# A change to a kernel

A Trainium2 kernel in raw Bass. Each change is traced through the code before it is run; then its result is given, and at the end why.

## The inputs

From the reference program:

~~~python
D_MODEL = 1024
BATCH = 1
SEQ = 1024
DEPTH = 2
DEC_BATCH = 1
DEC_SEQ = 64
PAST_LEN = 256
CHUNK = 64
QUERY_BLOCK = 128
N_EVEN = (DEPTH + 1) // 2
N_ODD = DEPTH // 2
MLA_HEADS = 8
Q_RANK = 384
KV_RANK = 256
NOPE_DIM = 64
ROPE_DIM = 32
V_DIM = 64
ROPE_THETA = 10000.0
MLA_WIDTH = MLA_HEADS * V_DIM
SC_WIDTH = 512
SC_K = 3
MIX_E = MLA_WIDTH + SC_WIDTH
DN_HEADS = 8
DN_DK = 128
DN_DV = 128
DN_CONV = 4
DN_KEY = DN_HEADS * DN_DK
DN_VAL = DN_HEADS * DN_DV
DN_QKV = 2 * DN_KEY + DN_VAL
D_FF = 2816
FF_K = 3
EVEN_IN = Q_RANK + KV_RANK + ROPE_DIM + 3 * SC_WIDTH
E_SPLITS = (Q_RANK, Q_RANK + KV_RANK, Q_RANK + KV_RANK + ROPE_DIM,
            Q_RANK + KV_RANK + ROPE_DIM + SC_WIDTH, Q_RANK + KV_RANK + ROPE_DIM + 2 * SC_WIDTH)
ODD_IN = DN_QKV + DN_VAL + 2 * DN_HEADS
O_SPLITS = (DN_QKV, DN_QKV + DN_VAL, DN_QKV + DN_VAL + DN_HEADS)
ALPHA = (2 * DEPTH) ** 0.25
BETA_INIT = (8 * DEPTH) ** -0.25
NORM_EPS = 1e-6
NEG_INF = -1e30
~~~

The reference program's inputs, by name, type and shape:

~~~text
x_prompt: float32 [1, 1024, 1024]
x_sample: float32 [1, 64, 1024]
cache_mla_latent: float32 [1, 1, 256, 256]
cache_mla_krope: float32 [1, 1, 256, 32]
state_sconv: float32 [1, 1, 2, 512]
state_dconv: float32 [1, 1, 3, 3072]
state_delta: float32 [1, 1, 8, 128, 128]
state_ffconv: float32 [2, 1, 2, 2816]
w_in_e: float32 [1, 1024, 2208]
g_qnorm: float32 [1, 384]
g_kvnorm: float32 [1, 256]
w_uq: float32 [1, 384, 768]
w_ukv: float32 [1, 256, 1024]
sc_w: float32 [1, 3, 512]
w_o_e: float32 [1, 1024, 1024]
w_in_o: float32 [1, 1024, 4112]
dconv_w: float32 [1, 4, 3072]
a_log: float32 [1, 8]
dt_bias: float32 [1, 8]
g_onorm: float32 [1, 128]
w_o_o: float32 [1, 1024, 1024]
w_ff_in: float32 [2, 1024, 5632]
ffconv_w: float32 [2, 3, 2816]
w_ff_out: float32 [2, 2816, 1024]
ln_mix_g: float32 [2, 1024]
ln_mix_b: float32 [2, 1024]
ln_ff_g: float32 [2, 1024]
ln_ff_b: float32 [2, 1024]
~~~

## The kernel

This version passes the check below. Parts that the changes do not touch are left out, as marked.

~~~python
from contextlib import ExitStack
import concourse.bass as bass
from concourse import mybir
F32 = mybir.dt.float32
F32R = mybir.dt.float32r
ALU = mybir.AluOpType
ACT = mybir.ActivationFunctionType
AX_X = mybir.AxisListType.X
LN_EXP = "natural_log_exp_and_others"
AHEAD = 4
EARLY = (7, 6, 1)
P = 128
# ... lines 13 to 24 left out
Q_RANK, KV_RANK, NOPE, ROPE, V_DIM = 384, 256, 64, 32, 64
# ... lines 26 to 37 left out
CH = 64
# ... lines 39 to 46 left out
LEVELS = 6
HG = HEADS // 2
# ... lines 49 to 59 left out
def settle(eng, sem):
    eng.sem_inc(sem, 1)
# ... lines 62 to 71 left out
class Sems:
# ... lines 73 to 78 left out
    def close(self):
# ... lines 80 to 82 left out
        for first, last in runs_of(sorted(handle.num for handle in self.limbo)):
            self.nc.gpsimd.sem_clear(range(first, last + 1))
# ... lines 85 to 95 left out
def split_unit(pool, m, s, base, j, per, i, ring, cols):
# ... lines 97 to 105 left out
    pool.tensor_tensor(m.wlo[:, k, 0:cols], m.wraw[:, r, 0:cols], m.whi[:, k, 0:cols].bitcast(F32),
                       ALU.subtract).then_inc(s("w_lo"), 1)
# ... lines 108 to 117 left out
def tile_product(pe, m, s, n0, per, i, ring, group, n_group, gper, slots, done=1, cols=P, first=False):
    k = n0 % ring
    pe.wait_ge(s("w_lo"), at(n0 + 1, per, i))
    for sp in range(SPL):
        if n_group >= 1:
            pe.wait_ge(s(f"free{group}"), at(SPL * (n_group - 1) + sp + 1, SPL * gper, i))
# ... lines 124 to 129 left out
        ins.then_inc(s(f"full{group}"), 1)
def front_block(nc, outer, m, d):
# ... lines 132 to 142 left out
    NU = len(UNITS)
# ... lines 144 to 154 left out
    def group(unit):
        return (1, ONE.index(unit)) if unit in ONE else (0, ZERO.index(unit))
# ... lines 157 to 190 left out
    with ExitStack() as mem:
# ... lines 192 to 305 left out
        def _(pool):
# ... lines 307 to 315 left out
            for n, unit in enumerate(WEIGHTS):
# ... lines 317 to 325 left out
                pool.tensor_tensor(lo, raw, hi.bitcast(F32), ALU.subtract).then_inc(s("w_lo"), 1)
# ... lines 327 to 481 left out
        def _(act):
            def high(t):
                c, n = TILES[t]
                act.wait_ge(s("x_turned"), t + 1)
                act.copy(m.xhi[:, :, c:c + n], tile_psum(t)).then_inc(s("hi_x"), 1)
            def scaled(t):
# ... lines 488 to 491 left out
                act.activation(zt[:, t % ZT, :, 0:n], tile_psum(t), ACT.Copy, scale=ALPHA).then_inc(s("zt0"), 1)
            def evacuate(unit, dst):
                i = ZERO.index(unit)
                r = wide(unit[0])
                for q in range(SPL):
                    act.wait_ge(s("full0"), SPL * i + q + 1)
                    act.copy(dst[:, SPLIT[q]], m.ps[0:r, q, 0:NS]).then_inc(s("free0"), 1)
# ... lines 499 to 512 left out
            def root(n):
# ... lines 514 to 520 left out
                act.activation(sd[:, SPLIT[q]], sd[:, SPLIT[q]], ACT.Exp, scale=-0.5).then_inc(s("rstd"), 1)
            def latent_row(t):
# ... lines 523 to 526 left out
                act.copy(rows[0:n, t % 2, :], m.ps[0:n, 7, 0:KV_RANK]).then_inc(s("rows"), 1)
# ... lines 528 to 557 left out
            for k in range(KKV):
                act.wait_ge(s("normed"), normed_count(SPL))
                act.copy(lhi[:, k, :], ckv[:, k, :]).then_inc(s("lhi"), 1)
            latent_row(1)
            for k in range(KQ):
                act.wait_ge(s("normed"), normed_count(2 * SPL))
                act.copy(qhi[:, k, :], cq[:, k, :]).then_inc(s("qhi"), 1)
# ... lines 565 to 578 left out
            for h in range(HEADS):
                for q in range(SPL):
                    act.wait_ge(s("q_full"), SPL * h + q + 1)
                    act.copy(m.qT[0:QK, h, SPLIT[q]], m.ps[0:QK, 3 * (h % 2) + q, 0:NS]).then_inc(s("q_free"), 1)
# ... lines 583 to 585 left out
            act.copy(krows[0:DEC, NTOK, :], m.ps[0:DEC, 6, NTOK * ROPE:9 * ROPE]).then_inc(s("krows"), 1)
# ... lines 587 to 597 left out
        def _(dve):
# ... lines 599 to 708 left out
            for t in range(NP2):
                dve.wait_ge(s("past_hi"), t + 1)
                cols = slice(t * P, (t + 1) * P)
                dve.tensor_tensor(plo[:, :, cols], m.ps[:, 6 + t, 0:2 * P].rearrange("p (k c) -> p k c", k=KKV),
                                  phi[:, :, cols].bitcast(F32), ALU.subtract).then_inc(s("past_lo"), 1)
# ... lines 714 to 730 left out
def attention_block(nc, ctx, m, d):
    s = Sems(nc, m.limbo, "att")
    HP = HEADS // 2
# ... lines 734 to 739 left out
    UNITS, PAIRS = [], []
# ... lines 741 to 751 left out
    NU, NPR = len(UNITS), len(PAIRS)
# ... lines 753 to 761 left out
    with ExitStack() as mem:
# ... lines 763 to 776 left out
        PIECES, AT_STEP = [], {}
        for hp in range(HP):
            done, thirds = PER * (hp + 1), [slice(q * NS, (q + 1) * NS) for q in range(SPL)]
            first = (NU // HP) * (hp + 1)
# ... lines 781 to 794 left out
        def _(pe):
# ... lines 796 to 825 left out
            def scale(w):
                hp, t, places = PAIRS[w]
# ... lines 828 to 834 left out
            def weigh(w):
                hp, t, places = PAIRS[w]
# ... lines 837 to 845 left out
                nb = len(todo[0])
# ... lines 847 to 863 left out
        def _(act):
# ... lines 865 to 879 left out
            def exps(g):
# ... lines 881 to 885 left out
                for k, (j, blocks) in enumerate(segs):
                    nk = width(blocks)
                    bias = ng[0:n, g % 2, k:k + 1] if small(g) else ng[0:n, g % 2, 0:1]
                    act.activation(pr[0:n, g % 2, k, 0:nk], m.ps[0:n, 2 * (g % 2) + k, 0:nk], ACT.Exp,
                                   bias=bias, scale=ATT_SCALE, accum_out=sm[0:n, g % 2, k:k + 1]).then_inc(s("exps"), 1)
            def scales(w):
                n = TILES[PAIRS[w][1]][1]
                act.wait_ge(s("scaled"), w + 1)
                act.copy(rb[:, w % 2, 0:n], m.ps[:, 6 + w % 2, P:P + n]).then_inc(s("scales"), 1)
            def high(n):
                slot, src, cols, ready = PIECES[n]
                act.wait_ge(s("outs"), ready)
# ... lines 898 to 901 left out
                act.copy(m.xhi[:, slot, cols], src[:, cols]).then_inc(s("hi"), 1)
# ... lines 903 to 916 left out
        def _(dve):
# ... lines 918 to 970 left out
            def outs(w):
                hp, t, places = PAIRS[w]
# ... lines 973 to 997 left out
        def _(pool):
            for hp in range(HP):
                pool.memset(attended(hp)[:, SEQ:S0], 0.0).then_inc(s("gap"), 1)
            for j in range(AHEAD):
# ... lines 1002 to 1005 left out
                pool.tensor_tensor(m.wlo[:, j, :], m.wraw[:, j % RAW, :], m.whi[:, j, :].bitcast(F32), ALU.subtract)\
# ... lines 1007 to 1016 left out
def layer_block(nc, ctx, m, d, name, w, slots, layer, ahead, loaded, early=()):
# ... lines 1018 to 1088 left out
    with ExitStack() as mem:
# ... lines 1090 to 1320 left out
        def _(pool):
# ... lines 1322 to 1326 left out
            def split(unit, hi, lo, x):
                pool.tensor_scalar(hi, x, 1.0, 1.0, ALU.mult, ALU.mult).then_inc(s("w_hi"), 1)
                pool.wait_ge(s("w_hi"), split_count(unit))
                pool.tensor_tensor(lo, x, hi.bitcast(F32), ALU.subtract).then_inc(s("w_lo"), 1)
            def weight_sums(i):
# ... lines 1332 to 1339 left out
                pool.tensor_tensor(s2, s1, gate[:, 0:BLOCK], ALU.subtract).then_inc(s("sums"), 1)
                pool.tensor_tensor(s3, gate[:, 0:BLOCK], up[:, 0:BLOCK], ALU.subtract).then_inc(s("sums"), 1)
            def last_weight_sum(i):
                gate = m.wraw[:, nth["gate", PLAIN + i] % RAW, :]
                pool.wait_ge(s("op_lo"), OPS * i + S2 + 1)
                pool.tensor_tensor(s2, gate[:, BLOCK:UNIT], s2, ALU.subtract).then_inc(s("sums"), 1)
            def operand_low(i, j):
                hi, lo = operand(OPS * i + j)
                pool.wait_ge(s("op_hi"), OPS * i + j + 1)
                pool.tensor_tensor(lo, source(i, j), hi.bitcast(F32), ALU.subtract).then_inc(s("op_lo"), 1)
            def split_gates(n):
# ... lines 1351 to 1360 left out
                for a, b in parts:
                    ins = pool.tensor_tensor(lo[:, :, a], x[:, :, b], hi[:, :, a].bitcast(F32), ALU.subtract)
                ins.then_inc(s("w_lo"), 1)
            def masks():
# ... lines 1365 to 1377 left out
                for b in range(2):
# ... lines 1379 to 1386 left out
                    for low, l in [(True, 0)] + [(False, l) for l in range(LEVELS)]:
# ... lines 1388 to 1454 left out
        def _(pe):
# ... lines 1456 to 1505 left out
            def moving(j, e, k):
                (hi, lo), k0, half = MOVING[j]
                n = SETS[e][half or 0]
# ... lines 1509 to 1544 left out
            def block_product(i, e, j):
# ... lines 1546 to 1554 left out
                for k in range(HQ):
                    c = slice(k * P, (k + 1) * P)
                    xh, xl = moving(j, e, k)
                    first = k == 0 and j < A12
                    pe.matmul(out, hi[:, c], xh, start=first, stop=False, skip_group_check=True)
# ... lines 1560 to 1562 left out
            def outs(c):
                pe.wait_ge(s("w_lo"), split_count(("out", CT * c + 1)))
                pe.wait_ge(s("h_lo"), CT * (c + 1))
                for n in range(CHUNK):
# ... lines 1567 to 1578 left out
                    group(m.ps[:, seq % RING, 0:NS], SPLIT[q], o, (c,))
            def group(out, cols, o, cs):
                w = slice(o * P, (o + 1) * P)
                steps = [CT * c + k for c in cs for k in range(CT)]
                for n, t in enumerate(steps):
                    r = slot("out", t)
                    hi, lo = hidden(t)
                    ins = mm3(pe, out, m.whi[:, r, w], m.wlo[:, r, w], hi[:, cols], lo[:, cols],
                              n == 0, n == len(steps) - 1)
                ins.then_inc(s("out_full"), 1)
            def tail(i):
# ... lines 1590 to 1595 left out
                group(m.ps[:, i % RING, 0:cols.stop - cols.start], cols, o, cs)
# ... lines 1597 to 1718 left out
        def _(act):
# ... lines 1720 to 1725 left out
            def root(r):
# ... lines 1727 to 1731 left out
                act.activation(rs[:, :], rs[:, :], ACT.Exp, scale=-0.5).then_inc(s("rstd"), 1)
# ... lines 1733 to 1737 left out
            def kept(i, q):
# ... lines 1739 to 1750 left out
                act.copy(dst, src).then_inc(s("odd_free"), 1)
# ... lines 1752 to 1767 left out
            def gates_kept(t):
                for q in range(SPL):
# ... lines 1770 to 1773 left out
                    act.copy(gb[:, GAP + q * NS:GAP + (q + 1) * NS], m.ps[:, q, 0:NS]).then_inc(s("free0"), 1)
# ... lines 1775 to 1781 left out
            def difference_high(n):
                x, hi = ((t1, t1hi), (t2, t2hi), (t3, t3hi))[n]
                act.wait_ge(s("diff"), (1, 2, 4)[n])
                act.copy(hi, x).then_inc(s("t_hi"), 1)
            def last_difference_high():
# ... lines 1787 to 1789 left out
                act.copy(t4hi, t4).then_inc(s("t_hi"), 1)
            def operand_high(i, j):
# ... lines 1792 to 1810 left out
                act.copy(operand(n)[0], source(i, j)).then_inc(s("op_hi"), 1)
            def first_kept(i, e):
# ... lines 1813 to 1815 left out
                act.copy(acc[:, 0:size(e)], m.ps[:, 4 * e, 0:size(e)]).then_inc(s("kept"), 1)
            def c11(i, e):
# ... lines 1818 to 1822 left out
                act.copy(gb[:, GAP + n.start:GAP + n.stop], m.ps[:, 4 * e, 0:size(e)]).then_inc(s("kept"), 1)
            def hidden_high(t):
# ... lines 1825 to 1828 left out
                act.copy(hi, lo.bitcast(F32)).then_inc(s("h_hi"), 1)
# ... lines 1830 to 1870 left out
            if odd:
# ... lines 1872 to 1897 left out
                for i in range(4, NODD):
# ... lines 1899 to 1901 left out
                    if i == 9:
# ... lines 1903 to 1905 left out
                        act.activation(m.nega[:, 0:1], m.alog, ACT.Exp).then_inc(s("gate_act"), 1)
                        act.wait_ge(s("gate_act"), 1)
                        act.activation(m.t0[:, :], m.t0[:, :], ACT.Exp, scale=-1.0).then_inc(s("gate_act"), 1)
# ... lines 1909 to 1912 left out
            else:
                for n, (q, c, k0) in enumerate(ROWS):
# ... lines 1915 to 1917 left out
                    act.activation(rcol[0:k0, n, 0:1], rcol[0:k0, n, 0:1], ACT.Exp, scale=-0.5).then_inc(s("row_rstd"), 1)
# ... lines 1919 to 1926 left out
                    for k in range(2):
                        ins = act.activation(m.wraw[0:k0, n % RAW, 512 * k:512 * (k + 1)], m.ps[0:k0, row_banks(n) + k, :],
                                             ACT.Identity, bias=rcol[0:k0, n, 1:2], scale=rcol[0:k0, n, 0:1])
                    ins.then_inc(s("row_scaled"), 1)
        @block.vector
        def _(dve):
# ... lines 1933 to 1961 left out
            def centre(r):
                dve.wait_ge(s("mean"), r + 1)
                for c in range(HALF):
                    z = m.z[:, 2 * c:2 * c + 2, SPLIT[r % SPL]]
                    dve.tensor_tensor(z, z, m.ps[:, MEAN, 0:NS].unsqueeze(1).to_broadcast([P, 2, NS]),
                                      ALU.subtract).then_inc(s("centred"), 1)
# ... lines 1968 to 1980 left out
            def low(r, k):
                cols = SPLIT[r % SPL]
                dve.wait_ge(s("hi"), KD * r + k + 1)
                dve.scalar_tensor_tensor(m.xlo[:, k, cols], m.z[:, k, cols], m.par[:, bias(r) + k:bias(r) + k + 1],
                                         m.xhi[:, k, cols].bitcast(F32), ALU.add, ALU.subtract).then_inc(s("lo"), 1)
# ... lines 1986 to 2046 left out
            def low_half(t):
                hi, lo = hidden(t)
                dve.wait_ge(s("h_hi"), t + 1)
                dve.tensor_tensor(lo, lo.bitcast(F32), hi.bitcast(F32), ALU.subtract).then_inc(s("h_lo"), 1)
            def difference(n):
# ... lines 2052 to 2059 left out
                dve.tensor_tensor(out, a, b, ALU.subtract).then_inc(s("diff"), 1)
            def difference_low(n):
# ... lines 2062 to 2065 left out
                dve.tensor_tensor(lo, x, hi.bitcast(F32), ALU.subtract).then_inc(s("t_lo"), 1)
# ... lines 2067 to 2190 left out
            def row_centred(n):
# ... lines 2192 to 2198 left out
                dve.scalar_tensor_tensor(r, m.ps[0:k0, row_banks(n):row_banks(n) + 2, :], mv[0:k0, n, 0:1], gain,
                                         ALU.subtract, ALU.mult).then_inc(s("row_centred"), 1)
# ... lines 2201 to 2280 left out
            def gate_columns():
# ... lines 2282 to 2284 left out
                for g in range(2):
                    r, hs = slice(CH * g, CH * (g + 1)), slice(HG * g, HG * (g + 1))
                    for k in range(2):
                        for b in range(2):
                            cols = slice(HEADS * k + HG * b, HEADS * k + HG * (b + 1))
                            nt = 9 if b == 0 else 8
                            ins = dve.tensor_copy(m.gcol[r, 0:nt, cols], turned[:, 0:nt, k, b, hs])
# ... lines 2292 to 2313 left out
class Pair:
    def __init__(self, k, i=None):
# ... lines 2316 to 2320 left out
        self.first = i is None and k == 0
        self.nb = self.n // CH
        self.J = HG * self.nb
    def blocks(self):
        return [slice(CH * b, CH * (b + 1)) for b in range(self.nb)]
    def chunk(self, b):
        return S0 if self.k == NPAIR else at(self.k * P + CH * b, 2 * P, self.i)
    def loaded(self):
        return 64 * NPAIR + 32 if self.k == NPAIR else self.th(64, 64)
    def group(self, l, b):
        return self.nb * l + b + 1
    def th(self, a, per):
        return at(a + per * self.k, 2 * per, self.i)
def delta_block(nc, ctx, m, d):
    s = Sems(nc, m.limbo, "dn")
    H, L = HEADS, CH
    GR = H // 2
    HALVES = (slice(0, GR), slice(GR, H))
    X_BANK = [None, 0] + [4] * (LEVELS - 2)
    with ExitStack() as mem:
        mem.callback(s.close)
        sb = lambda n, shape: mem.enter_context(nc.sbuf_tensor("dn_" + n, shape, F32))
        (ML, T, TT, X, MT, AT0, AT1, low, upi, ups, upl) = m.delta_small
        kq = (sb("q0", [P, H, P]), sb("q1", [P, H, P]))
        kk, kv = (sb(n, [P, 2, GR, 2, L]) for n in ("k", "v"))
        kz, sq, qs, rt = (sb(n, [P, H, P]) for n in ("z", "sq", "qs", "rt"))
        eg = sb("eg", [P, 2, H, L])
        GB = sb("gb", [P, 2, H, L])
        AT = (AT0, AT1)
        vt = (sb("vt0", [P, H, P]), sb("vt1", [P, H, P]))
        kc = (sb("kc0", [P, H, P]), sb("kc1", [P, H, P]))
        vn, Sg = (sb(n, [P, H, P]) for n in ("vn", "Sg"))
        ktl = (sb("ktl0", [P, H, P]), sb("ktl1", [P, H, P]))
        S = (sb("S0", [P, H, P]), sb("S1", [P, H, P]))
        given = kv[:, :, :, :, :].rearrange("p b hh g c -> p (b hh g c)").rearrange("p (h v) -> p h v", h=H)
        egl = sb("egl", [P, 2, 2, H])
        rk = sb("rk", [P, H, P])
        TT = (TT, sb("TT1", [P, H, L]))
        block = mem.enter_context(nc.Block())
        def inner(p):
            return GB[:, 0] if p.k == NPAIR else AT[p.odd]
        def solved(p):
            return GB[:, 1] if p.k == NPAIR else TT[p.odd]
        def rms_level(p):
            return LEVELS - 2 if p.k == NPAIR else LEVELS - 1
        def state(B, b):
            return given if B.k == NPAIR else S[b]
        def bank2(b, n=P):
            return m.ps[:, b:b + 2, :].rearrange("p b (h c) -> p (b h) c", c=P)[:, :, 0:n]
        def chunks(x, p):
            return x[:, 0:p.nb].rearrange("p b h g c -> p (b h g c)")
        def flat(x, p):
            return x[:, 0:p.J, :].rearrange("p h c -> p (h c)")
        def bank1(b):
            return m.ps[:, b, :].rearrange("p (h c) -> p h c", c=L)
        def masked(k, J):
            return m.masks[:, k, :].unsqueeze(1).to_broadcast([P, J, L])
        def places(b):
            for hh in range(GR):
                for g in range(2):
                    yield GR * g + hh, slice(L * g, L * (g + 1)), GR * b + hh
# ... lines 2382 to 2388 left out
        def _(sp):
            def heads_of(k, p):
                return d["qkvz"][k].rearrange("h p t -> p h t")[:, :, bass.ds(p.col, p.n)]
            def load_chunks(buf, k, p):
                for b in range(p.nb):
# ... lines 2394 to 2396 left out
            def load_gates(p):
                for b in range(p.nb):
                    for g in range(2):
                        src = d["gates"][bass.ds(p.th(b, 2), 1), :, GR * g:GR * (g + 1)].squeeze(0)
                        src = src.rearrange("k h c -> k (h c)")
                        sp.dma_start(GB[L * g:L * (g + 1), :, GR * b:GR * (b + 1)].rearrange("p k h c -> p k (h c)"),
                                     src.unsqueeze(0).to_broadcast([L, 2, GR * L])).then_inc(s("in_gb"), 16)
            def load_decays(p):
                for b, r in enumerate(p.blocks()):
                    src = d["gates"][bass.ds(p.th(b, 2), 1), 0].squeeze(0).rearrange("h c -> (h c)")
                    sp.dma_start(eg[:, b].rearrange("p h c -> p (h c)"),
                                 src.unsqueeze(0).to_broadcast([P, H * L])).then_inc(s("in_eg"), 16)
# ... lines 2409 to 2414 left out
            def run(A, B, C):
                if C:
                    sp.wait_ge(s("low_b"), A.th(1, 1))
                    settle(sp, s("settled_sp"))
                    sp.wait_ge(s("clip"), A.th(2, 2))
                    settle(sp, s("settled_sp"))
                    load_gates(C)
                    sp.wait_ge(s("vturned"), A.th(1, 1))
                    settle(sp, s("settled_sp"))
                    load_chunks(kv, 2, C)
                    sp.wait_ge(s("kturned"), A.th(1, 1))
                    settle(sp, s("settled_sp"))
                    sp.wait_ge(s("kc"), A.th(1, 1))
                    settle(sp, s("settled_sp"))
# ... lines 2429 to 2431 left out
                    settle(sp, s("settled_sp"))
                    sp.dma_start(kq[C.odd][:, :, 0:C.n], heads_of(0, C)).then_inc(s("in0"), 16)
                    sp.wait_ge(s("qd"), A.th(1, 1))
                    settle(sp, s("settled_sp"))
                    sp.wait_ge(s("egl"), A.th(1, 1))
                    settle(sp, s("settled_sp"))
# ... lines 2438 to 2441 left out
                if A:
                    if B:
                        sp.wait_ge(s("ofull"), B.th(1, 1))
                    settle(sp, s("settled_sp"))
# ... lines 2446 to 2468 left out
        def _(pool):
            pool.memset(S[0][:, :, :], 0.0).then_inc(s("S"), 1)
            pool.memset(m.eps[:, 1:2], EPS * EPS * DK * DK).then_inc(s("eps"), 1)
            def pre(C):
                J = C.J
                pool.wait_ge(s("dlow"), C.th(1, 1))
                pool.tensor_tensor(low[:, 0:J], low[:, 0:J], masked(m.LEV, J), ALU.mult).then_inc(s("low_m"), 1)
                pool.wait_ge(s("dup"), C.th(1, 1))
                pool.tensor_tensor(ups[:, 0:J], upi[:, 0:J], masked(m.UPS, J), ALU.mult).then_inc(s("ups_m"), 1)
                pool.wait_ge(s("low_m"), C.th(1, 1))
                pool.tensor_tensor(low[:, 0:J], low[:, 0:J], GB[:, 1, 0:J], ALU.mult).then_inc(s("low_b"), 1)
                pool.wait_ge(s("ups_m"), C.th(1, 1))
                bt = m.gcol[:, bass.ds(C.index, 1), H:H + J].squeeze(1).unsqueeze(2).to_broadcast([P, J, L])
                pool.tensor_tensor(ups[:, 0:J], ups[:, 0:J], bt, ALU.mult).then_inc(s("ups_b"), 1)
                pool.tensor_tensor(upi[:, 0:J], upi[:, 0:J], masked(m.UPI, J), ALU.mult).then_inc(s("upi_m"), 1)
                pool.wait_ge(s("ups_b"), C.th(1, 1))
                pool.tensor_tensor(upl[:, 0:J], ups[:, 0:J], masked(m.LEVT, J), ALU.mult).then_inc(s("upl"), 1)
            def levels_of(A, ls):
                for l in ls:
                    pool.wait_ge(s("MT"), A.th(1, 1))
                    pool.tensor_tensor(ML[:, l - 1, 0:A.J], MT[:, 0:A.J],
                                       m.levt[:, l - 1, :].unsqueeze(1).to_broadcast([P, A.J, L]),
                                       ALU.mult).then_inc(s("ML"), 1)
            def decayed(B, b):
# ... lines 2493 to 2496 left out
                pool.tensor_tensor(Sg[:, :, :], state(B, b)[:, :, :], egl[:, B.odd, b, :].unsqueeze(2).to_broadcast([P, H, P]),
# ... lines 2498 to 2508 left out
            def low_out(B):
                cols = bass.ds(B.col, B.n)
                pool.wait_ge(s("ohi"), B.th(1, 1))
                pool.tensor_tensor(m.xlo[:, :, cols], rt[:, :, 0:B.n], m.xhi[:, :, cols].bitcast(F32), ALU.subtract)\
                    .then_inc(s("olo"), 1)
            def split(j):
                last = Pair(NPAIR)
                pool.wait_ge(s(f"w_raw{j % RAW}"), 16 * (j // RAW + 1))
                if j < 3:
                    pool.wait_ge(s("X"), last.th(last.group((1, 3, 4)[j], 0), 2 * (LEVELS - 1)))
                else:
                    pool.wait_ge(s("Y"), last.th(last.group(LEVELS - 2, 0), 2 * (LEVELS - 1)))
# ... lines 2521 to 2523 left out
                pool.tensor_tensor(m.wlo[:, j, :], m.wraw[:, j % RAW, :], m.whi[:, j, :].bitcast(F32), ALU.subtract)\
# ... lines 2525 to 2570 left out
        def _(pe):
            def old_values(B, b):
                pe.wait_ge(s("kc"), B.th(1, 1))
                if not B.first:
                    pe.wait_ge(s("oln"), B.th(0, 1))
# ... lines 2576 to 2579 left out
                for h, half, j in places(b):
                    ins = pe.matmul(bank2(0)[half, j, :], kc[B.odd][:, h, r], state(B, b)[:, h, :], start=True, stop=True)
# ... lines 2582 to 2584 left out
                for h in range(H):
                    pe.matmul(bank2(2)[:, h, r], state(B, b)[:, h, :], kq[B.odd][:, h, r], start=h % GR == 0, stop=False)
            def solve(B, b):
                pe.wait_ge(s("r"), B.th(b + 1, 2))
                pe.wait_ge(s("TT"), B.th(B.group(LEVELS - 1, b), 2 * LEVELS))
                for h, half, j in places(b):
                    ins = pe.matmul(bank2(0)[half, j, :], solved(B)[half, j, :], vt[B.odd][half, j, :], start=True, stop=True)
                ins.then_inc(s("Tr"), 1)
            def state_step(B, b, A):
                if A:
                    pe.wait_ge(s("kln"), A.th(1, 1))
                pe.wait_ge(s("vn"), B.th(b + 1, 2))
                for h, half, j in places(b):
                    ins = pe.matmul(bank2(4)[:, h, :], ktl[B.odd][half, j, :], vn[half, j, :], start=True, stop=True)
                ins.then_inc(s("dS"), 1)
            def output(B, b):
                r = B.blocks()[b]
                for h, half, j in places(b):
                    ins = pe.matmul(bank2(2)[:, h, r], vn[half, j, :], inner(B)[half, j, :], start=False,
                                    stop=h % GR == GR - 1)
                ins.then_inc(s("o"), 1)
            def early(j, first=0, last=KD):
# ... lines 2607 to 2609 left out
                for k in range(first, last):
# ... lines 2611 to 2613 left out
            def squares_sum(B):
                pe.wait_ge(s("osum_in"), B.th(1, 1))
                for hs in HALVES:
                    ins = pe.matmul(bank2(0, B.n)[:, hs, :], m.ones[:, :], sq[:, hs, 0:B.n], start=True, stop=True)
                ins.then_inc(s("osum"), 1)
            def gram_k(A):
                settle(pe, s("settled_pe"))
                for b in range(A.nb):
                    for h, half, j in places(b):
                        kh = kk[:, b, h % GR, h // GR, :]
                        ins = pe.matmul(bank1(6)[half, j, :], kh, kh, start=True, stop=True)
                ins.then_inc(s("gramk"), 1)
            def gram_q(A):
                settle(pe, s("settled_pe"))
                for b, r in enumerate(A.blocks()):
                    for h, half, j in places(b):
                        ins = pe.matmul(bank1(7)[half, j, :], kk[:, b, h % GR, h // GR, :], kq[A.odd][:, h, r],
                                        start=True, stop=True)
                ins.then_inc(s("gramq"), 1)
            def turn(A, bank, x, name):
                settle(pe, s("settled_pe"))
                for b in range(A.nb):
                    for hh in range(GR):
# ... lines 2637 to 2642 stand in the diff
                    pe.wait_ge(s("sqk"), A.th(1, 1))
                    for b in range(A.nb):
                        ins = pe.matmul(bank2(4)[:, HALVES[b], :], m.ones[:, :], sq[:, HALVES[b], :],
                                        start=True, stop=True)
                    ins.then_inc(s("ksum"), 1)
                    pe.wait_ge(s("in2"), A.loaded())
                    if not A.first:
                        pe.wait_ge(s("TT"), A.th(0, 2 * LEVELS))
# ... lines 2651 to 2676 left out
                if A:
                    if B:
                        pe.wait_ge(s("vn"), B.th(B.nb, 2))
                    for l in range(1, LEVELS):
                        pe.wait_ge(s("ML"), A.th(l, LEVELS - 1))
                        if l == 2:
                            if B:
                                pe.wait_ge(s("S"), B.th(3, 2))
                            else:
# ... lines 2686 to 2698 stand in the diff
                            pe.wait_ge(s("kscaled"), A.th(A.nb, 2))
                        for b in range(A.nb):
                            pe.wait_ge(s("TT"), A.th(A.group(l - 1, b), 2 * LEVELS))
# ... lines 2702 to 2716 stand in the diff
                    pe.wait_ge(s("oln"), B.th(1, 1))
                    early(2)
            stages(pe, run)
        @block.scalar
        def _(act):
            act.preload_act_table_set(LN_EXP)
            def squares_k(C):
                act.wait_ge(s("in1"), C.loaded())
                act.activation(flat(sq, C), chunks(kk, C), ACT.Square).then_inc(s("sqk"), 1)
            def squares_q(A):
                act.wait_ge(s("in0"), A.th(16, 16))
                act.activation(qs[:, :, 0:A.n], kq[A.odd][:, :, 0:A.n], ACT.Square, scale=EPS ** 0.5 * DK)\
# ... lines 2729 to 2732 left out
            def decays_low(C):
                J = C.J
                act.wait_ge(s("clip"), C.th(1, 2))
                act.activation(low[:, 0:J], low[:, 0:J], ACT.Exp, scale=-1.0).then_inc(s("dlow"), 1)
            def decays_up(C):
                J = C.J
                act.wait_ge(s("clip"), C.th(2, 2))
                act.activation(upi[:, 0:J], upi[:, 0:J], ACT.Exp).then_inc(s("dup"), 1)
            def root_o(B):
# ... lines 2742 to 2745 left out
                act.activation(rt[:, :, 0:n], bank2(0, n), ACT.Ln, bias=m.eps[:, 1:2]).then_inc(s("oln"), 1)
            def rms(B):
                n = B.n
                act.wait_ge(s("oln"), B.th(1, 1))
                act.activation(rt[:, :, 0:n], rt[:, :, 0:n], ACT.Exp, scale=-0.5).then_inc(s("orms"), 1)
            def high_out(B):
                act.wait_ge(s("ofull"), B.th(1, 1))
                settle(act, s("settled_act"))
                act.activation(m.xhi[:, :, bass.ds(B.col, B.n)], rt[:, :, 0:B.n], ACT.Copy).then_inc(s("ohi"), 1)
            def run(A, B, C):
                if A:
                    n = A.n
# ... lines 2758 to 2770 stand in the diff
                    act.wait_ge(s("in_eg"), A.th(32, 32) if n == P else 32 * NPAIR + 16)
                    nb = len(A.blocks())
                    act.activation(eg[:, 0:nb], eg[:, 0:nb], ACT.Exp).then_inc(s("eg"), 1)
                    act.wait_ge(s("eg"), A.th(1, 1))
                    act.copy(egl[:, A.odd, 0:nb, :], eg[:, 0:nb, :, L - 1:L].squeeze(3)).then_inc(s("egl"), 1)
                if B and not A:
                    squares_o(B)
                if A:
                    for l in range(1, LEVELS):
                        for b in range(A.nb):
                            hs = HALVES[b]
                            act.wait_ge(s("X"), A.th(A.group(l - 1, b), 2 * (LEVELS - 1)))
                            act.copy(X[:, hs, :], bank1(X_BANK[l] + b)[:, hs, :]).then_inc(s("Xs"), 1)
                        if B and l == 1:
                            squares_o(B)
                        if l == 2:
                            if B:
                                act.wait_ge(s("osum_in"), B.th(1, 1))
                            squares_q(A)
                            if C:
                                decays_low(C)
                        if l == 3:
                            if C:
# ... lines 2794 to 2810 left out
        def _(dve):
            def differences(C):
                J = C.J
                dve.wait_ge(s("in_gb"), C.loaded())
                gc = m.gcol[:, bass.ds(C.index, 1), 0:J].squeeze(1).unsqueeze(2).to_broadcast([P, J, L])
                dve.tensor_tensor(GB[:, 0, 0:J], GB[:, 0, 0:J], gc, ALU.subtract).then_inc(s("diff"), 1)
                dve.wait_ge(s("diff"), C.th(1, 1))
                dve.tensor_scalar(low[:, 0:J], GB[:, 0, 0:J], 0.0, None, ALU.max).then_inc(s("clip"), 1)
                dve.tensor_scalar(upi[:, 0:J], GB[:, 0, 0:J], 0.0, None, ALU.min).then_inc(s("clip"), 1)
            def new_values(B, b):
                hs = HALVES[b]
                beta = m.gcol[:, bass.ds(B.index, 1), H + GR * b:H + GR * (b + 1)].squeeze(1).unsqueeze(2)
                dve.wait_ge(s("Tr"), B.th(b + 1, 2))
                dve.tensor_tensor(vn[:, hs, :], bank2(0)[:, hs, :], beta.to_broadcast([P, GR, P]), ALU.mult)\
                   .then_inc(s("vn"), 1)
            def residue(B, b):
                hs = HALVES[b]
                v = vt[B.odd][:, hs, :]
                dve.wait_ge(s("vt"), B.th(1, 1))
                dve.wait_ge(s("kS"), B.th(b + 1, 2))
                dve.tensor_tensor(v, v, bank2(0)[:, hs, :], ALU.subtract).then_inc(s("r"), 1)
            def state_add(B, b):
                dve.wait_ge(s("dS"), B.th(b + 1, 2))
                dve.wait_ge(s("Sg"), B.th(b + 1, 2))
                dve.tensor_tensor(S[1 - b][:, :, :], bank2(4), Sg[:, :, :], ALU.add).then_inc(s("S"), 1)
# ... lines 2836 to 2840 left out
            def run(A, B, C):
                if A:
                    n, J, tt = A.n, A.J, solved(A)
                    if B:
                        residue(B, 0)
                    dve.wait_ge(s("rk"), A.th(1, 1))
                    dve.tensor_tensor(chunks(kk, A), chunks(kk, A), flat(rk, A), ALU.mult).then_inc(s("kn"), 1)
                elif B:
                    residue(B, 0)
                if B:
                    new_values(B, 0)
                if A:
                    dve.wait_ge(s("gramk"), A.th(1, 1))
                    dve.wait_ge(s("low_b"), A.th(1, 1))
# ... lines 2855 to 2866 stand in the diff
                    dve.wait_ge(s("upi_m"), A.th(1, 1))
                    dve.tensor_tensor(inner(A)[:, 0:J], bank1(7)[:, 0:J], upi[:, 0:J], ALU.mult).then_inc(s("AT"), 1)
                if B and B.n == P:
                    residue(B, 1)
                if A:
                    dve.tensor_tensor(tt[:, 0:J], tt[:, 0:J], masked(m.EYE, J), ALU.add).then_inc(s("TT0"), 1)
                if B and B.n == P:
                    new_values(B, 1)
                if A:
                    dve.wait_ge(s("kturned"), A.th(1, 1))
                    for b in range(A.nb):
                        dve.tensor_tensor(ktl[A.odd][:, HALVES[b]], bank2(6)[:, HALVES[b]],
                                          upi[:, HALVES[b], L - 1:L].to_broadcast([P, GR, P]), ALU.mult)\
                           .then_inc(s("kscaled"), 1)
                    dve.wait_ge(s("T0"), A.th(1, 1))
                    dve.wait_ge(s("TT0"), A.th(1, 1))
                    for b in range(A.nb):
                        dve.sem_inc(s("T"), 1)
                        dve.sem_inc(s("TT"), 1)
                if B and B.n == P:
                    state_add(B, 1)
                if A:
                    for l in range(1, LEVELS):
# ... lines 2890 to 2898 stand in the diff
                            dve.wait_ge(s("AT"), A.th(1, 1))
                            differences(C)
                        if B and l == rms_level(A):
                            normed(B)
                elif B:
                    normed(B)
            dve.memset(m.xhi[:, :, SEQ:S0].bitcast(F32), 0.0)
            dve.memset(m.xlo[:, :, SEQ:S0].bitcast(F32), 0.0)
            differences(Pair(0))
            stages(dve, run)
def build(nc, d):
    with ExitStack() as ctx:
# ... lines 2911 to 2928 left out
        with ExitStack() as c:
            sb(c, "dn_wraw", [P, RAW, UNIT])
            m.delta_small = [sb(c, "dn_ML", [P, LEVELS - 1, HEADS, CH])]
            m.delta_small += [sb(c, "dn_" + n, [P, HEADS, CH])
                              for n in ("T", "TT", "X", "MT", "AT0", "AT1", "low", "upi", "ups", "upl")]
        sb(ctx, "w_place", [P, RAW + 8, UNIT])
        m.ps = ctx.enter_context(nc.psum_tensor("ps", [P, 8, 512], F32))
# ... lines 2936 to 2946 left out
        with ExitStack() as c:
# ... lines 2948 to 2950 left out
            m.levt = sb(c, "levt", [P, LEVELS - 1, CH])
# ... lines 2952 to 2963 left out
        with ExitStack() as c:
            sb(c, "gates_place", [P, 9 * 16 + 8 + (LEVELS + 4) * CH])
# ... lines 2966 to 2980 left out
def kernel(**inputs):
# ... lines 2982 to 2985 left out
    half = ROPE // 2
    inv = np.power(np.float32(10000.0), -np.arange(half, dtype=np.float32) / np.float32(half))
# ... lines 2988 to 3005 left out
~~~

## The check

Each version is built for the chip and then run in the instruction-level simulator with its race detector on. The run must end, and the outputs must be finite and agree with the reference within bounds. A version can fail by a data race, a semaphore race, a deadlock, NaN or inf, wrong values, a read of memory that it has not written, or a refusal by the build. The simulator fills memory that was never written with NaN and refuses most reads of bytes that still belong to an earlier tile. The race detector takes semaphore waits and drains, with what follows from them, as order. Queue order serves between TensorE's matmuls and transposes, except in the row-tile case below; on another engine it does not order a compute instruction's write after an earlier compute instruction's read, whatever the distance. It also counts as data races, when nothing orders them, two engines on one PSUM bank and 32-partition quadrant, reads included; two matmuls from different row tiles of one tiling mode into one bank and quadrant; and two Pool instructions in which different Q7 cores both read or both write the same 16 partitions, the cores being counted from each operand's start partition. A wait on an engine's compute instruction covers its earlier compute instructions. Most reads of SBUF or PSUM bytes last written under another tensor's name are refused, padding included.

## Change 1, to the kernel above

~~~diff
--- before.py
+++ after.py
@@ -2637,6 +2637,23 @@
                         ins = pe.transpose(bank2(bank)[:, GR * b + hh, :],
                                            x[:, b, hh].rearrange("p g c -> p (g c)"), m.ident[:, :])
                 ins.then_inc(s(name), 1)
+            def cross(A, l, b):
+                pe.wait_ge(s("T"), A.th(A.group(l - 1, b), 2 * (LEVELS - 1)))
+                settle(pe, s("settled_pe"))
+                for h, half, j in places(b):
+                    ins = pe.matmul(bank1(X_BANK[l] + b)[half, j, :], ML[half, l - 1, j, :], T[half, j, :],
+                                    start=True, stop=True)
+                ins.then_inc(s("X"), 1)
+            def update(A, l, b):
+                for h, half, j in places(b):
+                    ins = pe.matmul(bank1(6 + b)[half, j - GR * b, :], solved(A)[half, j, :], X[half, j, :],
+                                    start=True, stop=True)
+                ins.then_inc(s("YT"), 1)
+            def turned_update(A, l, b):
+                for h, half, j in places(b):
+                    ins = pe.matmul(bank1(6 + b)[half, GR + j - GR * b, :], X[half, j, :], solved(A)[half, j, :],
+                                    start=True, stop=True)
+                ins.then_inc(s("Y"), 1)
             def run(A, B, C):
                 if A:
                     n = A.n
@@ -2686,13 +2703,11 @@
                                 pe.wait_ge(s("kln"), A.th(1, 1))
                         if A.k == NPAIR and l == LEVELS - 1:
                             early(0, 0, 1)
-                        for b in range(A.nb):
-                            pe.wait_ge(s("T"), A.th(A.group(l - 1, b), 2 * (LEVELS - 1)))
-                            settle(pe, s("settled_pe"))
-                            for h, half, j in places(b):
-                                ins = pe.matmul(bank1(X_BANK[l] + b)[half, j, :], ML[half, l - 1, j, :], T[half, j, :],
-                                                start=True, stop=True)
-                            ins.then_inc(s("X"), 1)
+                        cross(A, l, 0)
+                        if A.nb == 2:
+                            if l >= 2:
+                                turned_update(A, l - 1, 1)
+                            cross(A, l, 1)
                         if A.k == NPAIR and l == LEVELS - 1:
                             early(0, 1, 2)
                         if l == 1:
@@ -2702,15 +2717,13 @@
                             pe.wait_ge(s("Xs"), A.th(A.group(l - 1, b), 2 * (LEVELS - 1)))
                             settle(pe, s("settled_pe"))
                             if l < LEVELS - 1:
-                                for h, half, j in places(b):
-                                    pe.matmul(bank1(6 + b)[half, j - GR * b, :], solved(A)[half, j, :], X[half, j, :],
-                                              start=True, stop=True)
-                            for h, half, j in places(b):
-                                ins = pe.matmul(bank1(6 + b)[half, GR + j - GR * b, :], X[half, j, :], solved(A)[half, j, :],
-                                                start=True, stop=True)
-                            ins.then_inc(s("Y"), 1)
+                                update(A, l, b)
+                            if b == 0:
+                                turned_update(A, l, 0)
                         if B and l == 2:
                             squares_sum(B)
+                    if A.nb == 2:
+                        turned_update(A, LEVELS - 1, 1)
                 elif B:
                     early(1)
                     squares_sum(B)
@@ -2758,13 +2771,13 @@
                     act.wait_ge(s("ksum"), A.th(1, 1))
                     act.activation(rk[:, 0:A.J, :], bank2(4)[:, 0:A.J, :], ACT.Ln, bias=m.eps[:, 0:1])\
                        .then_inc(s("kln"), 1)
+                    act.wait_ge(s("kln"), A.th(1, 1))
+                    act.activation(rk[:, 0:A.J, :], rk[:, 0:A.J, :], ACT.Exp, scale=-0.5).then_inc(s("rk"), 1)
                     act.wait_ge(s("vturned"), A.th(1, 1))
                     settle(act, s("settled_act"))
                     if A.k >= 2:
                         act.wait_ge(s("Tr"), A.th(-2, 2))
                     act.copy(vt[A.odd][:, 0:A.J, :], bank2(6)[:, 0:A.J, :]).then_inc(s("vt"), 1)
-                    act.wait_ge(s("kln"), A.th(1, 1))
-                    act.activation(rk[:, 0:A.J, :], rk[:, 0:A.J, :], ACT.Exp, scale=-0.5).then_inc(s("rk"), 1)
                 if B and B.k >= 1:
                     high_out(Pair(B.k - 1))
                 if A:
@@ -2855,12 +2868,12 @@
                     dve.wait_ge(s("upl"), A.th(1, 1))
                     dve.tensor_tensor(tt[:, 0:J], bank1(6)[:, 0:J], upl[:, 0:J], ALU.mult).then_inc(s("TTa"), 1)
                     dve.tensor_tensor(MT[:, 0:J], bank1(6)[:, 0:J], ups[:, 0:J], ALU.mult).then_inc(s("MT"), 1)
+                if B:
+                    state_add(B, 0)
+                if A:
                     dve.wait_ge(s("TTa"), A.th(1, 1))
                     dve.wait_ge(s("MT"), A.th(1, 1))
                     dve.tensor_tensor(bank1(6)[:, 0:J], bank1(6)[:, 0:J], low[:, 0:J], ALU.mult).then_inc(s("Ta"), 1)
-                if B:
-                    state_add(B, 0)
-                if A:
                     dve.wait_ge(s("Ta"), A.th(1, 1))
                     dve.tensor_tensor(T[:, 0:J], bank1(6)[:, 0:J], masked(m.EYE, J), ALU.add).then_inc(s("T0"), 1)
                     dve.wait_ge(s("gramq"), A.th(1, 1))
@@ -2890,9 +2903,10 @@
                         for b in range(A.nb):
                             hs = HALVES[b]
                             y = bank1(6 + b)
+                            if l < LEVELS - 1:
+                                dve.wait_ge(s("YT"), A.th(A.group(l - 1, b), 2 * (LEVELS - 2)))
+                                dve.tensor_tensor(T[:, hs], T[:, hs], y[:, 0:GR], ALU.subtract).then_inc(s("T"), 1)
                             dve.wait_ge(s("Y"), A.th(A.group(l - 1, b), 2 * (LEVELS - 1)))
-                            if l < LEVELS - 1:
-                                dve.tensor_tensor(T[:, hs], T[:, hs], y[:, 0:GR], ALU.subtract).then_inc(s("T"), 1)
                             dve.tensor_tensor(tt[:, hs], tt[:, hs], y[:, GR:H], ALU.subtract).then_inc(s("TT"), 1)
                         if l == 1 and C:
                             dve.wait_ge(s("kscaled"), A.th(A.nb, 2))
~~~

### Trace

**Step 1. The hunks.**
- H1 (PE): new helpers. `cross` holds the old X matmuls. `update` writes `bank1(6+b)[half, 0:GR]` and increments a new semaphore `YT`. `turned_update` writes `bank1(6+b)[half, GR:H]` and increments `Y`.
- H2 (PE): the order becomes `cross(l,0)`, `turned_update(l-1,1)` for l≥2, `cross(l,1)`.
- H3 (PE): per b, `update` if l<5, then `turned_update(l,0)` for b=0; `turned_update(5,1)` follows the loop.
- H4 (ACT): the `rk` Exp moves ahead of the `vt` copy.
- H5 (DVE): `state_add(B,0)` moves ahead of the `Ta` product in bank 6.
- H6 (DVE): the `T` subtract waits on `YT`, the `TT` subtract on `Y`.

**Step 2. Counts of `YT` and `Y`.** LEVELS=6 and GR=HG. `group(l,b)=nb*l+b+1` and `th(a,per)=at(a+per*k,…)`.
- `YT`: l=1..4, nb=2 gives 8 increments per pair, and the wait uses `2*(LEVELS-2)`=8. For k=0 the thresholds are l=1: 1,2 and l=4: 7,8. For k=1 they start at 9. For NPAIR (nb=1) they are 8·NPAIR+1..4.
- `Y` increments in the order (1,0),(1,1),(2,0),…,(5,0),(5,1). (1,1) is issued in level 2 before (2,0), and (5,1) after the loop. That is 10 per pair, matching `2*(LEVELS-1)`.
- With nb=1 only `turned_update(l,0)` runs, 5 times, as before, so the `Y` wait in Pool's `split` keeps its meaning.

Both counters agree with their waits.

**Step 3. Does PE write bank 6 while DVE reads it?** For k=0, l=1, b=0, PE runs the waits on `TT`≥1 and `Xs`≥1 and then issues, with no wait between them:
- `update(A,1,0)`: 8 matmuls into bank 6 columns 0:256, ending in `ins.then_inc(s("YT"), 1)`.
- `turned_update(A,1,0)`: 8 matmuls into `bank1(6 + b)[half, GR + j - GR * b, :]`, bank 6 columns 256:512, with `half` alternating 0:64 and 64:128, so all four quadrants are written.

DVE runs `dve.wait_ge(s("YT"), …)` with threshold 1 and then `dve.tensor_tensor(T[:, hs], T[:, hs], y[:, 0:GR], ALU.subtract)`, with `y = bank1(6 + b)` = bank 6 on all 128 partitions.

The `YT` wait orders this read after the `update` matmuls only. The `turned_update` matmuls come later in PE's queue. The wait on `Y`, which used to precede both subtracts, now stands after this read. In the other direction, PE has no wait on `T` between `update` and `turned_update(l,0)`; its next `T` wait is in `cross(2,0)`.

The Trainium skill, page "PSUM — Partial Sum Buffer", states that two engines on one bank and quadrant collide even at disjoint columns, and that guarding has to go by bank and quadrant rather than by address. The check counts exactly this as a data race. A TensorE write and a VectorE read of bank 6 are unordered at the first level of the first pair, and again for l=2,3,4 of every pair, the nb=1 pair included.

**Step 4. Bank 7, b=1.** `update(1,1)` writes bank 7 columns 0:256 and `YT` reaches 2. DVE reads `y[:,0:GR]` in bank 7 after that, but only after its (1,0) subtracts. PE goes on to level 2. `cross(2,0)` waits `T`≥`group(1,0)`=3. The two `sem_inc` give `T`=2 and the (1,0) subtract gives 3, so that wait covers only the b=0 read.

`turned_update(1,1)` then writes bank 7 columns 256:512. The (1,1) subtract makes `T`=4, and PE waits for 4 only inside `cross(2,1)`, which is issued afterwards. The other printed waits at l==2 are on `ML`, and on `S` or `kln`. `S`≥`B.th(3,2)` comes from `state_add(B,1)`, which precedes the DVE level loop. None of these follows the bank 7 read. This is a second unordered PE-write/DVE-read pair, on bank 7.

**Step 5. Operands of the delayed `turned_update(l-1,1)`.** It reads `X[half, 4:8]` and `solved(A)[half, 4:8]`.
- ACT overwrites `X[:, HALVES[1]]` for level l after `X`≥`group(l-1,1)`, incremented by `cross(l,1)`. That is a later PE instruction, and a wait on it covers the earlier ones.
- DVE overwrites `tt[:, hs]` after the `Y` wait that this product itself increments.
- Its inputs were waited for in level l-1, b=1 (`TT`, `Xs`).
- `update(l,1)` rewrites bank 7 after `TT`≥`group(l-1,1)`. For l=2 that is 4: two `sem_inc` plus the (1,0) and (1,1) subtracts, which covers DVE's earlier reads of that bank.

Values and these orders hold.

**Step 6. Deadlock in the new order?** For level 2, DVE (1,0) needs `YT`=1 and `Y`=1, both issued in level 1. That yields `T`=3, which releases `cross(2,0)`. `turned_update(1,1)` follows without a wait and gives `Y`=2. DVE (1,1) needs `YT`=2 for `T`=4, which releases `cross(2,1)`.

DVE's `differences(C)` after level 1 now comes after `Y`=2, which PE issues past its l==2 waits on `ML`, `S` and `kln`. `ML` comes from Pool after `MT`, `S` from a DVE instruction before the loop, and `kln` from ACT's start. On the printed lines none depends on `differences(C)`. Pool's run order is left out. At l=5, `turned_update(5,1)` after the loop gives `Y`=10 and DVE finishes. No cycle appears in the printed code.

**Step 7. Row tiles.** `turned_update(l-1,1)` in bank 7 follows `cross(l,0)` in bank 4, a different bank. Against `update(l-1,1)` in bank 7, each row half writes its own partition half, so different row tiles land in different quadrants. `cross(l,1)` begins with a wait and `settle` and writes bank 5. `squares_sum(B)` at l==2 writes banks 0–1. No matmul-against-matmul conflict arises from these neighbours.

**Step 8. H4.** The Exp keeps `act.wait_ge(s("kln"), …)` directly after the Ln that writes `rk`. The `vt` copy keeps its waits on `vturned` and `Tr`. One question remains: did `gram_k`'s write of bank 6 rely on `rk` to follow the `vt` copy out of banks 6–7? In the old order the chain was copy, `rk`, DVE `kn`, then PE. In the new order `rk` no longer covers the copy. The PE waits before `gram_k` (lines 2651–2676) are left out, so this stays open as a possible further race.

**Step 9. H5.** `state_add(B,0)` waits on `dS` and `Sg`, reads banks 4–5, and writes `S[1]`; it does not touch bank 6. `state_step` waits on `vn`, which `new_values(B,0)` produces earlier in the DVE stream. The `Ta` product keeps its waits on `TTa` and `MT`. Whether PE places a `Ta` wait before `state_step(B,0)` is in the lines left out; no printed line has one.

**Step 10. Weighing.** Counts match, the operands are those of the old matmuls, no memory is added, and no deadlock shows. The fault of step 3 rests entirely on printed lines. The `T` subtract reading bank 6 and `turned_update(A,1,0)` writing bank 6 have no order in either direction on any schedule, and they are met at level 1 of pair 0. The bank 7 pair of step 4 ranks second. The open point of step 8 would be of the same kind. The forecast is a data race, a PSUM bank conflict between TensorE and VectorE.

Verdict before the run: it fails with a data race (chance of passing: 4 in 100).

### Result

The version failed with a data race.

~~~text
PsumBankConflict: PSUM bank conflict (core 0): DVE READ(ps) and the earlier PE WRITE(ps) both use PSUM bank 6, partitions 0-31, and nothing orders them: the earlier instruction is PE instruction #10992 and engine DVE is only synchronized with PE instructions through #10985.
Prior Instruction I-21427 :  PE Matmult out=[dt.float32@ps_set+3520:[[4096, 64], [1, 64]]] in=[dt.float32@dn_TT_set+192:[[512, 64], [1, 64]], dt.float32@dn_X_set+192:[[512, 64], [1, 64]]] start_tensor_calc=True stop_tensor_calc=True tile_size=(64, 64) tile_position=(0, 0) 
Current Instruction I-25699 : DVE TensorTensor wait:S[dn_YT]>=1 out=[dt.float32@dn_T_set:[[512, 128], [1, 256]]] in=[dt.float32@dn_T_set:[[512, 128], [1, 256]], dt.float32@ps_set+3072:[[4096, 128], [1, 256]]] op=AluOpType.subtract  update:S[dn_T]++1
~~~

## Trying a fix

Step 3 found this: I-25699 reads ps+3072, bank 6, after YT>=1, covering PE through #10985; #10992, `turned_update(A, 1, 0)` with j=3, writes 3072+448. The b=0 read must wait for `Y`. Step 4's bank 7 pair needs `T` before `turned_update(A, l - 1, 1)`.

~~~diff
--- before.py
+++ after.py
@@ -2707,4 +2707,6 @@
                         if A.nb == 2:
                             if l >= 2:
+                                pe.wait_ge(s("T"), A.th(A.group(l - 1, 1), 2 * (LEVELS - 1)))
+                                settle(pe, s("settled_pe"))
                                 turned_update(A, l - 1, 1)
                             cross(A, l, 1)
@@ -2906,4 +2908,6 @@
                             if l < LEVELS - 1:
                                 dve.wait_ge(s("YT"), A.th(A.group(l - 1, b), 2 * (LEVELS - 2)))
+                                if b == 0:
+                                    dve.wait_ge(s("Y"), A.th(A.group(l - 1, b), 2 * (LEVELS - 1)))
                                 dve.tensor_tensor(T[:, hs], T[:, hs], y[:, 0:GR], ALU.subtract).then_inc(s("T"), 1)
                             dve.wait_ge(s("Y"), A.th(A.group(l - 1, b), 2 * (LEVELS - 1)))
~~~

For b=0 both products end before DVE reads bank 6. For b=1 the `T` subtract needs only `YT`, so PE's wait for `T` at 4 in level 2 and 10 in level 5 can be met before `Y`, without a cycle. All increments keep their counts. The moves of `state_add(B, 0)` and the `rk` Exp rest partly on left-out PE lines; pair 0 passed its `gram_k` unreported, which makes a second fault there less likely. Chance of passing: 80 in 100.

The patched version passed the check.

The patch cures: it orders the bank 6 and bank 7 pairs. The PSUM split no longer lets the b=0 `T` subtract overlap `turned_update(A, l, 0)`, and delayed b=1 products wait for their `T` subtract. Bank 7's wait was not tested alone; nothing ran on a chip. "must wait for `Y`" is false, a PE wait on `T` would serve; "needs `T`" is false in the same way, since a `Y` wait before the b=1 `T` subtract would order the bank 7 pair without a cycle; "All increments keep their counts" is false, `settled_pe` gains four per two-block pair.

## Why change 1 failed

The rule: two engines on one PSUM bank and quadrant need an order, even at disjoint columns. The check states it, as does the Trainium skill, page "PSUM — Partial Sum Buffer". In the passing kernel one `Y` wait preceded both subtracts and covered both matmul groups. A chip would be harmed: by that page an overlap raises `PSUM_COLLISION` and colliding reads mostly return wrong data (not run).

The trace in hindsight. Step 3 decided it; step 4's bank 7 pair follows from the printed waits, apart from the `ML` wait, whose place in Pool's run order is left out. No run met that pair alone.

Step 8 rested on left-out lines: its chain "copy, `rk`, DVE `kn`, then PE" assumes a PE wait that is not printed. Step 9 left a `Ta` wait open, also on left-out lines. The patched version keeps both reorderings and passed, so both doubts close for the check. Step 6 depended on Pool's unprinted run order. The patched version still delays `turned_update(A,1,1)` past PE's level 2 waits, adds waits and ran to the end, so that doubt closes too.

To carry over. When one semaphore over two matmul groups is split so that a reader starts after the first group, check which PSUM bank and quadrants the second group writes; disjoint columns do not separate them. Either the groups use different banks or different quadrants, or the read waits for the last matmul into its bank and quadrants, or the second group waits for the read.
